# A change to a kernel

A Trainium2 kernel in Tile. Each change is traced through the code before it is run; then its result is given, and at the end why.

## The inputs

From the reference program:

~~~python
D_MODEL = 1024
BATCH = 1
SEQ = 256
DEPTH = 1
CONV_DIM = 512
CONV_GROUPS = 8
CONV_K = 3
HGRN_HEADS = 4
HGRN_DK = 128
HGRN_DV = 128
HGRN_FDIM = HGRN_HEADS * HGRN_DK
HGRN_VDIM = HGRN_HEADS * HGRN_DV
CHUNK = 32
N_BRANCH = 2
IN_COL_SIZES = (CONV_DIM, CONV_DIM, CONV_DIM,
                HGRN_FDIM, HGRN_FDIM, HGRN_FDIM, HGRN_VDIM, HGRN_VDIM,
                D_MODEL, D_MODEL)
IN_COLS = 3 * CONV_DIM + 3 * HGRN_FDIM + 2 * HGRN_VDIM + N_BRANCH * D_MODEL
N_EXPERTS = 32
TOP_K = 4
D_FF = D_MODEL
SWIGLU_ALPHA = 1.702
SWIGLU_LIMIT = 7.0
MOE_BLOCK = 256
DN_ALPHA = (2.0 * DEPTH) ** 0.25
DN_BETA = (8.0 * DEPTH) ** -0.25
LN_EPS = 1e-5
RMS_EPS = 1e-6
kernel_name = "hybrid_conv_hgrn2_moe_deepnorm_encoder"
_drawn_inputs = setup_inputs
def setup_inputs(seed: int = 0) -> dict:
    key = jax.random.key(seed)
    ks = jax.random.split(key, 20)
    f32 = jnp.float32
    def nrm(k, shape, s):
        return jax.random.normal(k, shape, f32) * s
    return {
        "x": nrm(ks[0], (BATCH, SEQ, D_MODEL), 1.0),
        "w_in": nrm(ks[1], (DEPTH, D_MODEL, IN_COLS), D_MODEL ** -0.5),
        "conv_w": nrm(ks[2], (DEPTH, CONV_K, CONV_DIM), CONV_K ** -0.5),
        "p_a": nrm(ks[3], (DEPTH, CONV_DIM, D_MODEL), CONV_DIM ** -0.5),
        "hgrn_lb_logits": nrm(ks[4], (2, DEPTH + 1, HGRN_FDIM), 0.3),
        "hgrn_norm_w": 1.0 + nrm(ks[5], (DEPTH, HGRN_VDIM), 0.02),
        "p_b": nrm(ks[6], (DEPTH, HGRN_VDIM, D_MODEL), HGRN_VDIM ** -0.5),
        "w_o": nrm(ks[7], (DEPTH, D_MODEL, D_MODEL), D_MODEL ** -0.5 * DN_BETA),
        "ln1_g": 1.0 + nrm(ks[8], (DEPTH, D_MODEL), 0.02),
        "ln1_b": nrm(ks[9], (DEPTH, D_MODEL), 0.02),
        "w_router": nrm(ks[10], (DEPTH, D_MODEL, N_EXPERTS), D_MODEL ** -0.5),
        "b_router": nrm(ks[11], (DEPTH, N_EXPERTS), 0.01),
        "w1": nrm(ks[12], (DEPTH, N_EXPERTS, D_MODEL, 2 * D_FF), D_MODEL ** -0.5),
        "b1": nrm(ks[13], (DEPTH, N_EXPERTS, 2 * D_FF), 0.01),
        "w2": nrm(ks[14], (DEPTH, N_EXPERTS, D_FF, D_MODEL), D_FF ** -0.5 * DN_BETA),
        "b2": nrm(ks[15], (DEPTH, N_EXPERTS, D_MODEL), 0.01),
        "ln2_g": 1.0 + nrm(ks[16], (DEPTH, D_MODEL), 0.02),
        "ln2_b": nrm(ks[17], (DEPTH, D_MODEL), 0.02),
    }
def setup_inputs(seed=0):
    import zlib
    import numpy as np
    out = dict(_drawn_inputs(seed))
    spreads = {}
    factors = {'hgrn_lb_logits': 5.659,
     'hgrn_norm_w': 8.0,
     'b_router': 3.28,
     'b1': 8.0,
     'b2': 8.0,
     'ln2_g': 2.857,
     'ln2_b': 2.874}
    for name, (base, spread) in spreads.items():
        noise = np.random.default_rng([zlib.crc32(name.encode()), seed]).standard_normal(out[name].shape)
        drawn = base * np.exp(spread * noise) if base else spread * noise
        out[name] = __import__('jax').numpy.asarray(drawn.astype(out[name].dtype))
    for name, factor in factors.items():
        out[name] = (out[name] * factor).astype(out[name].dtype)
    return out
~~~

## The kernel

This version passes the check below. Parts that the changes do not touch are left out, as marked.

~~~python
from contextlib import ExitStack
import concourse.bass as bass
import concourse.tile as tile
from concourse import mybir
from concourse._compat import with_exitstack
from concourse.bass import ds
from concourse.masks import make_identity
F32 = mybir.dt.float32
BF16 = mybir.dt.bfloat16
I32 = mybir.dt.int32
U32 = mybir.dt.uint32
F32R = mybir.dt.float32r
AF = mybir.ActivationFunctionType
OP = mybir.AluOpType
AX = mybir.AxisListType
P = 128
T = 256
NT = T // P
DM = 1024
NK = DM // P
NH = 4
CH = 32
NCH = T // CH
NE = 32
TOPK = 4
DFF = 1024
CAP = 64
OFF = 1024.0
NA, NB, NC_, ND = 4, 9, 4, 4
DN_ALPHA = 2.0 ** 0.25
LIMIT = 7.0
SW_ALPHA = 1.702
LN_EPS = 1e-5
RMS_EPS = 1e-6
@with_exitstack
def encoder(ctx: ExitStack, tc: tile.TileContext, x, w_in, conv_w, p_a, lbl, norm_w, p_b, w_o, ln1_g, ln1_b,
# ... lines 37 to 40 left out
    w_r, w1, b1, w2, b2 = w_r[0], w1[0], b1[0], w2[0], b2[0]
    out = out[0]
    mm = nc.tensor.matmul
    H2 = 2 * P
    const = ctx.enter_context(tc.tile_pool(name="const", bufs=1))
    psum = ctx.enter_context(tc.tile_pool(name="psum", bufs=4, space=bass.MemoryType.PSUM))
    chunks_a = ctx.enter_context(tc.tile_pool(name="chunks_a", bufs=NA, side="right"))
    mix_ctx = ExitStack()
    m1 = mix_ctx.enter_context(tc.tile_pool(name="operands", bufs=1))
    sp = mix_ctx.enter_context(tc.tile_pool(name="split", bufs=3))
    m2_ctx = ExitStack()
    mp = m2_ctx.enter_context(tc.tile_pool(name="mixer", bufs=1))
    rt = ctx.enter_context(tc.tile_pool(name="routing", bufs=1, side="right"))
    chunks_b = ctx.enter_context(tc.tile_pool(name="chunks_b", bufs=NB, side="right"))
    chunks_c = ctx.enter_context(tc.tile_pool(name="chunks_c", bufs=NC_, side="right"))
    def bank(tag, name):
        return psum.tile([P, 512], F32, name=name, tag=tag, bufs={"a": 3, "b": 5}[tag])
    def rows_chunk(src, k, pool=chunks_a, cuts=1):
        ck = pool.tile([P, 2048], F32, name="ck")
        if k == 1:
            nc.sync.dma_start(ck, src)
            return ck
        v, src = ck.rearrange("p (k f) -> p k f", k=k), src.rearrange("(k p) f -> p k f", p=P)
        for i in range(cuts):
            ks = slice(i * k // cuts, (i + 1) * k // cuts)
            nc.sync.dma_start(v[:, ks], src[:, ks])
        return v
    xs = const.tile([P, NT, DM], F32, name="xs")
    nc.sync.dma_start(xs[:, 0, :], x[0:P, :])
    nc.sync.dma_start(xs[:, 1, :], x[P:T, :])
    xh = m1.tile([P, NK, T], F32R, name="xh", tag="xh")
    xl = m1.tile([P, NK, T], F32R, name="xl", tag="xl")
    yah = m1.tile([P, 4, T], F32R, name="yah", tag="yah")
    yal = m1.tile([P, 4, T], F32R, name="yal", tag="yal")
    ybh = m1.tile([P, 4, T], F32R, name="ybh", tag="ybh")
    ybl = m1.tile([P, 4, T], F32R, name="ybl", tag="ybl")
    NR = 64
    rows = mp.tile([NR, P], F32, name="rows")
    def load_rows():
        nc.sync.dma_start(rows[0:16, :], lbl.rearrange("a l (h d) -> (a l h) d", d=P))
        nc.sync.dma_start(rows[16:28, :], conv_w.rearrange("k (j d) -> (k j) d", d=P))
        nc.sync.dma_start(rows[28:32, :], norm_w.rearrange("a (h d) -> (a h) d", d=P))
        nc.sync.dma_start(rows[32:40, :], ln1_g.rearrange("a (k d) -> (a k) d", d=P))
        nc.sync.dma_start(rows[40:48, :], ln1_b.rearrange("a (k d) -> (a k) d", d=P))
        nc.sync.dma_start(rows[48:56, :], ln2_g.rearrange("a (k d) -> (a k) d", d=P))
        nc.sync.dma_start(rows[56:64, :], ln2_b.rearrange("a (k d) -> (a k) d", d=P))
    ident = const.tile([P, P], F32, name="ident")
    make_identity(nc, ident)
    mhalf = const.tile([P, 2], F32, name="mhalf")
    nc.vector.memset(mhalf, -0.5)
    seg = mp.tile([P, 2 * T], F32, name="seg")
    nc.vector.memset(seg, 1.0)
    nc.vector.memset(seg.rearrange("p (c t) -> p c t", t=CH)[:, :, 0:1], 0.0)
    smask_f = mp.tile([P, 2, NT, CH], F32, name="smask_f")
# ... lines 95 to 101 left out
    smask = mp.tile([P, 2, NT, CH], U32, name="smask")
    nc.vector.tensor_copy(smask, smask_f)
    tri = const.tile([P, P], BF16, name="tri")
# ... lines 105 to 109 left out
    ones_sq = const.tile([P, P], BF16, name="ones_sq")
    nc.vector.memset(ones_sq, 1.0)
    iota_e = const.tile([P, NE], F32, name="iota_e")
    nc.gpsimd.iota(iota_e, pattern=[[1, NE]], base=0, channel_multiplier=0, allow_small_or_imprecise_dtypes=True)
    iota_s = const.tile([P, CAP], F32, name="iota_s")
    nc.gpsimd.iota(iota_s, pattern=[[1, CAP]], base=-int(OFF), channel_multiplier=0,
                   allow_small_or_imprecise_dtypes=True)
    ones_row = const.tile([1, P], F32, name="ones_row")
    nc.vector.memset(ones_row, 1.0)
    stack = const.tile([P, NE], F32, name="stack")
# ... lines 120 to 122 left out
    sel = const.tile([96, NE], BF16, name="sel")
    nc.vector.tensor_copy(sel, stack[0:96, :])
    cols = const.tile([P, NR], F32, name="cols")
# ... lines 126 to 128 left out
    g1c, b1c, g2c, b2c = cols[:, 32:40], cols[:, 40:48], cols[:, 48:56], cols[:, 56:64]
    lb = mp.tile([P, 2, NH], F32, name="lb")
    oml = mp.tile([P, 2, NH], F32, name="oml")
    noml = mp.tile([P, 2, NH], F32, name="noml")
    def constants():
# ... lines 134 to 137 left out
        lmax = mp.tile([P, 2, NH], F32, name="lmax")
        nc.vector.tensor_max(lmax, lg4[:, :, 0], lg4[:, :, 1])
        lex = mp.tile([P, 2, 2, NH], F32, name="lex")
# ... lines 141 to 144 left out
        lsum = mp.tile([P, 2, NH], F32, name="lsum")
# ... lines 146 to 151 left out
    def mm3(dst, pairs, start, stop):
        todo = [(st[a], mv[b]) for a, b in ((0, 0), (0, 1), (1, 0)) for st, mv in pairs]
        for i, (st, mv) in enumerate(todo):
            mm(dst, st, mv, start=start and i == 0, stop=stop and i == len(todo) - 1, skip_group_check=True)
    def two_parts(hi, lo, src):
        nc.scalar.copy(hi, src)
        nc.vector.tensor_tensor(lo, src, hi, op=OP.subtract)
    assert (NB, NC_) == (9, 4)
    hold_c = [chunks_c.tile([P, 2048], F32, name="ck") for _ in range(NC_)]
# ... lines 161 to 166 left out
    hold = [chunks_b.tile([P, 2048], F32, name="ck") for _ in range(NB)]
# ... lines 168 to 170 left out
    kt = lf
# ... lines 172 to 175 left out
    gs = mp.tile([P, 2, 2, NCH], F32, name="gs")
    gr = mp.tile([P, 2, 2, NCH], F32, name="gr")
    vs = rt.tile([P, 2, NT, 2, P], F32, name="v", tag="xg")
    cfs = rt.tile([P, 2, 2, NT, CH], F32, name="cf", tag="oneh", bufs=2)
    ybs = [rt.tile([P, NT, P], F32, name="yb", tag=t, bufs=n) for t, n in (("oneh", 2), ("oh", 1))]
# ... lines 181 to 183 left out
    op_, held = [], []
    steps, loads, loaded = [], [], []
    later, tasks, parts, last_use = [], [], {}, {}
    def add_load(load):
        loads.append(load)
        return len(loads) - 1
    def add_step(ck, view, shape, products, after=None, tiles=None):
        last_use[ck] = len(steps)
        steps.append((ck, view, shape, products, after, tiles))
    def load_on(n):
        while len(loaded) < len(loads) and (len(loaded) < NA or last_use[len(loaded) - NA] < n):
            loaded.append(loads[len(loaded)]())
    def split(n):
        ck, view, shape, _, _, tiles = steps[n]
        src = view(loaded[ck])
        if tiles:
            hi, lo = tiles()
        else:
            hi = sp.tile([P] + shape, F32R, name="hi")
            lo = sp.tile([P] + shape, F32R, name="lo")
        nc.scalar.copy(hi, src)
        nc.vector.tensor_tensor(lo, src, hi, op=OP.subtract)
        parts[n] = (hi, lo)
    ahead, PF = [], [8, 10, 26, 29, 34, 37, 39, 40, 42, 43, 47, 53, 58, 58]
    pools = {"a": chunks_a, "b": chunks_b, "c": chunks_c}
    ring = "b" * NB + "c" * NC_ + "a" * NA + "d" * ND
    turn = [0]
    def slot():
        turn[0] += 1
        return pools[ring[(turn[0] - 1) % len(ring)]]
    def load_w1_part(e, k):
        return rows_chunk(w1[e, k * P:(k + 1) * P, :], 1, slot())
    def load_w2_part(e, q):
        return rows_chunk(w2[e, 2 * q * P:(2 * q + 2) * P, :], 2, slot())
    def load_ahead():
        e, j = divmod(len(ahead), NK + 4)
        ahead.append(load_w1_part(e, j) if j < NK else load_w2_part(e, j - NK))
    def run(first, last):
        for n in range(first, last):
# ... lines 223 to 232 left out
            for i in range(2):
# ... lines 234 to 236 left out
                for t in list(tasks):
                    if n + i / 2 >= t[0] and (2 * n + i) % t[2] == 0 and next(t[1], "end") == "end":
                        tasks.remove(t)
    def project(c0, after, natural=False):
        state = {}
        def half(h):
            def products(w, i):
                if h == 0 and i == 0:
                    state["ps"] = bank("a", "pj").rearrange("p (i f) -> p i f", i=2)
                pv = state["ps"]
                s = slice(i * P, (i + 1) * P)
                if natural:
                    pairs = [((xh[:, k, s], xl[:, k, s]), (w[0][:, k - 4 * h, :], w[1][:, k - 4 * h, :]))
                             for k in range(4 * h, 4 * h + 4)]
                else:
                    pairs = [((w[0][:, k - 4 * h, s], w[1][:, k - 4 * h, s]), (xh[:, k, :], xl[:, k, :]))
                             for k in range(4 * h, 4 * h + 4)]
                mm3(pv[:, i, :], pairs, h == 0 and i == 0, h == 1)
            return products
        ck = add_load(lambda: rows_chunk(w_in[:, c0:c0 + H2], NK, cuts=2 if c0 == 1536 else 1))
# ... lines 257 to 259 left out
    def got_q(p):
        def f(ps):
            hs = slice(2 * p, 2 * p + 2)
            nc.scalar.activation(qT[:, hs, :], ps, AF.Sigmoid)
            later.append(lambda: nc.vector.tensor_mul(qT[:, hs, :], qT[:, hs, :], ps))
        return f
    def got_f(p, d):
        def f(ps):
            nc.scalar.activation(sig[p][:, d], ps, AF.Sigmoid)
        return f
    def got_i(p):
        def f(ps):
            nc.scalar.copy(vs[:, p], ps.rearrange("p n (h e) -> p n h e", h=2))
        return f
# ... lines 274 to 300 left out
        at = lambda i: [dec[:, d].rearrange("p (h c t) -> p h c t", h=2, t=CH)[:, :, :, i if d == 0 else CH - 1 - i]
                        for d in range(2)]
# ... lines 303 to 313 left out
        nc.scalar.activation(flat(kt), flat(xx), AF.Exp, scale=-1.0)
# ... lines 315 to 323 left out
    def head(h):
        p, h2 = h // 2, h % 2
        v, qp, dg, kn, S, yb = vs[:, p], xxs[p], dgs[:, h2], kns[:, h2], Ss[h2], ybs[h2]
# ... lines 327 to 347 left out
        for tt in range(NT):
# ... lines 349 to 368 left out
        for tt in range(NT):
# ... lines 370 to 377 left out
        ss = mp.tile([P, NT], F32, name="ss", bufs=2)
        for tt in range(NT):
# ... lines 380 to 382 left out
        rs = mp.tile([P, NT], F32, name="rs", bufs=2)
        nc.gpsimd.tensor_tensor(rs, ss, mhalf[:, 0:NT], op=OP.pow)
        yield
        for tt in range(NT):
# ... lines 387 to 389 left out
        for tt in range(NT):
# ... lines 391 to 396 left out
    def got_c(p):
        def f(ps):
            nc.scalar.copy(cc, ps)
            nc.gpsimd.memset(z[:, :, 0:1], 0.0)
            nc.gpsimd.memset(z[:, :, T + 1:T + 2], 0.0)
        return f
    def got_h(p):
        def f(ps):
            nc.vector.tensor_mul(z[:, :, 1:T + 1], cc, ps)
            def conv():
                for i in range(2):
                    j = 2 * p + i
                    nc.scalar.activation(cc[:, i], z[:, i, 0:T], AF.Copy, scale=taps[:, 0, j:j + 1])
                    for n in (1, 2):
                        nc.vector.scalar_tensor_tensor(cc[:, i], z[:, i, n:n + T], taps[:, n, j:j + 1], cc[:, i],
                                                       op0=OP.mult, op1=OP.add)
            later.append(conv)
        return f
    def got_b(p):
        def f(ps):
            nc.vector.tensor_mul(cc, cc, ps)
            later.append(lambda: two_parts(yah[:, 2 * p:2 * p + 2, :], yal[:, 2 * p:2 * p + 2, :], cc))
        return f
    def got_g(p):
        def f(ps):
            hs = slice(2 * p, 2 * p + 2)
            nc.scalar.activation(gwT[:, hs, :], ps, AF.Sigmoid)
            def silu():
                for i in range(2):
                    h = 2 * p + i
                    nc.vector.scalar_tensor_tensor(gwT[:, h, :], gwT[:, h, :], nw[:, h:h + 1], ps[:, i, :],
                                                   op0=OP.mult, op1=OP.mult)
            later.append(silu)
        return f
    def got_gate(q, i):
        return lambda ps: nc.scalar.activation(sg[q][:, i], ps, AF.Sigmoid)
    wr = const.tile([P, NK, NE], F32, name="wr")
    br_col = mp.tile([NE, 1], F32, name="br_col")
    bsp = const.tile([96, 2 * DM], BF16, name="bsp")
    rrow = const.tile([P, 2, NE], F32, name="rrow")
    def load_small():
        nc.sync.dma_start(wr, w_r.rearrange("(k p) e -> p k e", p=P))
        nc.sync.dma_start(br_col, b_r.rearrange("a e -> e a"))
        yield
    def biases():
        def load(src):
            bf = half_of(8, len(bfs) % 2)[0:96]
            for r in range(3):
                nc.sync.dma_start(bf[r * NE:(r + 1) * NE, :], src)
            return bf
# ... lines 447 to 459 left out
    def router_constants():
# ... lines 461 to 467 left out
        rcol = mp.tile([P, 2], F32, name="rcol")
# ... lines 469 to 482 left out
        def products(wp, jj):
            if jj == 0:
                state["ps"] = bank("a", "ab").rearrange("p (i t) -> p i t", i=2)
            s = slice(jj * P, (jj + 1) * P)
            mm3(state["ps"][:, jj, :], [((wp[0][:, k, s], wp[1][:, k, s]), (yh[:, k, :], yl[:, k, :]))
                                        for k in range(4)], jj == 0, True)
        def after():
            nc.vector.tensor_mul(sg[q][:, i], sg[q][:, i], state["ps"])
            if i:
                nc.vector.tensor_tensor(sg[q][:, 0], sg[q][:, 0], sg[q][:, 1], op=OP.add)
                two_parts(mxh[:, 2 * q:2 * q + 2, :], mxl[:, 2 * q:2 * q + 2, :], sg[q][:, 0])
        add_step(branch_ck[i], lambda ck: ck[:, :, (q % 2) * H2:(q % 2 + 1) * H2], [4, H2], products, after)
    branch_ck = {}
    def out_step(k):
        if k % 2 == 0:
            branch_ck["o"] = add_load(lambda: rows_chunk(w_o[k * P:(k + 2) * P, :], 2))
        def products(w, tt):
            if k >= 4:
                if tt:
                    held.append((k, w))
                return
            if k == 0 and tt == 0:
                op_.extend([bank("b", f"op{n}{i}") for i in range(2)] for n in range(NT))
            for i in range(2):
                c, s = slice(i * 512, (i + 1) * 512), slice(tt * P, (tt + 1) * P)
                mm3(op_[tt][i], [((mxh[:, k, s], mxl[:, k, s]), (w[0][:, c], w[1][:, c]))], k == 0, False)
        tiles = None
        if k >= 6:
            tags = ("yah", "yal") if k == 6 else ("ybh", "ybl")
            tiles = lambda: [m1.tile([P, 1024], F32R, name=f"wo{k}{i}", tag=t) for i, t in enumerate(tags)]
# ... lines 513 to 539 left out
    ENG = {mybir.EngineType.SP, mybir.EngineType.PE, mybir.EngineType.Activation, mybir.EngineType.DVE,
           mybir.EngineType.Pool}
    with tc.manual_schedule(engines=ENG):
# ... lines 543 to 546 left out
        for tt in range(NT):
# ... lines 548 to 555 left out
        mxh = m1.tile([P, NK, T], F32R, name="mxh", tag="xh")
        mxl = m1.tile([P, NK, T], F32R, name="mxl", tag="xl")
# ... lines 558 to 560 left out
    run(n_br + 4, n_br + NK)
    def wo_part(tt, i, part):
        c, s = slice(i * 512, (i + 1) * 512), slice(tt * P, (tt + 1) * P)
        for k, w in part:
            mm3(op_[tt][i], [((mxh[:, k, s], mxl[:, k, s]), (w[0][:, c], w[1][:, c]))], False, k == NK - 1)
    def moe_tile(n):
        shape, dt, bufs = {"g": ([P, 512], F32, 1), "s": ([P, 512], F32, 1), "a": ([P, 512], F32, 1),
                           "aT": ([P, 4, P], F32, 1), "gT": ([P, 2, NT, P], F32, 1),
                           "ys0": ([P, 512], F32, 1), "ys1": ([P, 512], F32, 1),
                           "gated": ([P, NT, 3, CAP], F32, 1), "xg": ([P, NK, 2 * CAP], F32, 1),
                           "oneh": ([P, NT, 2, CAP], F32, 2)}[n]
        return (rt if n in ("xg", "oneh") else ep).tile(shape, dt, name=n, tag=n, bufs=bufs)
    def swiglu(gl, ln):
        g, s, a = moe_tile("g"), moe_tile("s"), moe_tile("a")
        nc.vector.tensor_scalar(g, gl, LIMIT, None, op0=OP.min)
        nc.scalar.activation(s, g, AF.Sigmoid, scale=SW_ALPHA)
        nc.vector.tensor_tensor(g, g, s, op=OP.mult)
        nc.vector.tensor_scalar(a, ln, LIMIT, -LIMIT, op0=OP.min, op1=OP.max)
        nc.vector.scalar_tensor_tensor(a, a, 1.0, g, op0=OP.add, op1=OP.mult)
        return a
    def bias_mm(dst, e, lo, n=512, start=True, **kw):
        mm(dst, sel[:, e:e + 1].to_broadcast([96, CAP]), bsp[:, lo:lo + n], start=start, stop=False, **kw)
    def first_layer(e, xg, c1, aT=None):
        e2 = e % 2
        hb = [bank("a", f"hb{i}") for i in range(2)]
        for i in range(2):
            for ct in range(2):
                bias_mm(hb[i][ct * 64:(ct + 1) * 64, :], e, i * DFF + ct * 512)
        yield
        for k, i in [(k, i) for k in range(NK - 2) for i in range(2)] + [(k, i) for i in range(2) for k in (6, 7)]:
            if (k, i) == (2, 0):
                yield
            for ct in range(2):
                lo = i * DFF + ct * 512
                mm(hb[i][ct * 64:(ct + 1) * 64, :], xg[:, k, e2 * CAP:(e2 + 1) * CAP], c1[k][:, lo:lo + 512],
                   start=False, stop=k == NK - 1)
        a = swiglu(hb[0], hb[1])
        yield
        tp = bank("a", "atp")
        for j in range(4):
            nc.tensor.transpose(tp[:, j * P:(j + 1) * P], a[:, j * P:(j + 1) * P], ident)
        if aT is None:
            aT = moe_tile("aT")
        nc.scalar.copy(aT, tp.rearrange("p (j s) -> p j s", j=4))
        yield aT
    def norm_factors(stats, tag):
        nf = rt.tile([P, 4], F32, name=f"nf{tag}")
        mu, var, ve, rs = (nf[:, i:i + 1] for i in range(4))
        nc.vector.bn_aggr(nf[:, 0:2], stats)
        nc.vector.tensor_scalar(ve, var, LN_EPS, None, op0=OP.add)
        nc.gpsimd.tensor_tensor(rs, ve, mhalf[:, 0:1], op=OP.pow)
        return mu, rs
    zn = xs
    msk = rt.tile([P, NT, NE], BF16, name="msk")
    mx = rt.tile([P, NT, 8], F32, name="mx")
    oh = rt.tile([P, NT * TOPK, NE], F32, name="oh", tag="oh")
    pos = const.tile([P, NT, NE], F32, name="pos")
    oneh0 = moe_tile("oneh")
    g0 = [None, None]
    def gather0(tt, ks=range(NK)):
        for k in ks:
            if tt == 0 and k % 4 == 0:
                g0[k // 4] = bank("b", f"g0{k}")
            mm(g0[k // 4][:, k % 4 * P:(k % 4 + 1) * P], zn[:, tt, k * P:(k + 1) * P],
               oneh0[:, tt].rearrange("p e s -> p (e s)"), start=tt == 0 and k % 4 == 0, stop=tt == 1,
               skip_group_check=True)
    def route(tt):
        hT = rt.tile([P, NK, P], F32, name="hT", tag="xg")
        st = rt.tile([P, 2, 6], F32, name=f"st1{tt}")
        for i in range(2):
            s = slice(i * 512, (i + 1) * 512)
            nc.vector.scalar_tensor_tensor(zn[:, tt, s], xs[:, tt, s], DN_ALPHA, op_[tt][i], op0=OP.mult, op1=OP.add)
            nc.vector.bn_stats(st[:, i, :], zn[:, tt, s])
            if i:
                mu, rs = norm_factors(st, f"1{tt}")
                nm = rt.tile([P, 2], F32, name=f"nm{tt}")
                nc.vector.tensor_scalar(nm[:, 0:1], mu, -1.0, None, op0=OP.mult)
            yield
            tp = bank("a", "htp")
            for k4 in range(4):
                k = i * 4 + k4
                nc.tensor.transpose(tp[:, k4 * P:(k4 + 1) * P], zn[:, tt, k * P:(k + 1) * P], ident)
            nc.scalar.copy(hT[:, i * 4:i * 4 + 4, :], tp.rearrange("p (k t) -> p k t", k=4))
            if i == 0:
                yield
        yield
        rp = bank("a", "rp")
        for k in range(NK):
            g = k % 4
            mm(rp[g * NE:(g + 1) * NE, 0:P], wr[:, k, :], hT[:, k, :], start=k < 4, stop=k >= 4)
        r4 = rt.tile([P, P], F32, name="r4")
        nc.vector.tensor_copy(r4, rp[:, 0:P])
        nc.vector.tensor_scalar(nm[:, 1:2], nm[:, 0:1], rs, None, op0=OP.mult)
        yield
        lp = bank("a", "lp")[:, 0:NE]
        mm(lp, r4, stack, start=True, stop=True)
        lg = rt.tile([P, NE], F32, name="lg")
        nc.vector.scalar_tensor_tensor(lg, rrow[:, 1, :], nm[:, 0:1], lp, op0=OP.mult, op1=OP.add)
        nc.vector.scalar_tensor_tensor(lg, lg, rs, rrow[:, 0, :], op0=OP.mult, op1=OP.add)
        for i in range(2):
            s = slice(i * 512, (i + 1) * 512)
            nc.scalar.activation(zn[:, tt, s], zn[:, tt, s], AF.Identity, bias=nm[:, 1:2], scale=rs)
        ix = rt.tile([P, 8], U32, name="ix")
        nc.vector.max(mx[:, tt, :], lg)
        nc.vector.max_index(ix, mx[:, tt, :], lg)
        ixf = rt.tile([P, TOPK], F32, name="ixf")
        nc.vector.tensor_copy(ixf, ix[:, 0:TOPK])
        oht = oh[:, tt * TOPK:(tt + 1) * TOPK, :]
        nc.vector.tensor_tensor(oht, iota_e[:, None, :].to_broadcast([P, TOPK, NE]),
                                ixf[:, :, None].to_broadcast([P, TOPK, NE]), op=OP.is_equal)
        with nc.allow_low_precision("zeros and ones"):
            nc.vector.tensor_reduce(msk[:, tt, :], oht.rearrange("p k e -> p e k"), axis=AX.X, op=OP.add)
        yield
        pp = bank("a", "pp")[:, 0:NE]
        if tt:
            mm(pp, ones_sq, msk[:, 0, :], start=True, stop=False)
        mm(pp, tri, msk[:, tt, :], start=tt == 0, stop=True)
        nc.vector.tensor_copy(pos[:, tt, :], pp)
        nc.vector.tensor_tensor(oneh0[:, tt], iota_s[:, None, :].to_broadcast([P, 2, CAP]),
                                pos[:, tt, 0:2, None].to_broadcast([P, 2, CAP]), op=OP.is_equal)
        yield
    with tc.manual_schedule(engines={mybir.EngineType.PE, mybir.EngineType.DVE}):
        r0, r1 = route(0), route(1)
        wo_part(0, 0, held)
# ... lines 685 to 712 left out
    def gathered(gp, xg, kk):
        for k4 in range(4):
            k = 4 * kk + k4
            src = gp[:, k4 * P:(k4 + 1) * P]
            if kk:
                nc.scalar.activation(xg[:, k, :], src, AF.Identity, bias=b1c[:, k:k + 1], scale=g1c[:, k:k + 1])
            else:
                nc.vector.tensor_scalar(xg[:, k, :], src, g1c[:, k:k + 1], b1c[:, k:k + 1], op0=OP.mult, op1=OP.add)
    mix_ctx.close()
    ep = ctx.enter_context(tc.tile_pool(name="experts", bufs=1, reuse_waits="tile"))
    pools["d"] = ctx.enter_context(tc.tile_pool(name="chunks_d", bufs=ND, side="right", reuse_waits="tile"))
    acc = ep.tile([P, NT, DM], F32, name="acc")
# ... lines 725 to 727 left out
    gt = const.tile([P, NT, NE], F32, name="gt")
    gov = const.tile([P, NT, NE], F32, name="gov")
    over_i = const.tile([1, 1], I32, name="over_i")
    def gates():
        e4 = rt.tile([P, NT, TOPK], F32, name="e4")
        nc.vector.tensor_tensor(e4, mx[:, :, 0:TOPK], mx[:, :, 0:1].to_broadcast([P, NT, TOPK]), op=OP.subtract)
        nc.scalar.activation(e4, e4, AF.Exp)
        s4 = rt.tile([P, NT], F32, name="s4")
        nc.vector.tensor_reduce(s4, e4, axis=AX.X, op=OP.add)
        nc.vector.reciprocal(s4, s4)
        nc.vector.tensor_tensor(e4, e4, s4[:, :, None].to_broadcast([P, NT, TOPK]), op=OP.mult)
        nc.vector.tensor_tensor(oh, oh, e4.rearrange("p n k -> p (n k)")[:, :, None].to_broadcast([P, NT * TOPK, NE]),
                                op=OP.mult)
        nc.vector.tensor_reduce(gt, oh.rearrange("p (n k) e -> p n e k", n=NT), axis=AX.X, op=OP.add)
        nc.vector.scalar_tensor_tensor(gov, pos, float(CAP) - OFF, gt, op0=OP.is_ge, op1=OP.mult)
        cnt = bank("a", "cnt")
        for tt in range(NT):
            mm(cnt[0:1, 0:NE], ones_sq[:, 0:1], msk[:, tt, :], start=tt == 0, stop=tt == NT - 1)
        over = rt.tile([1, 2], F32, name="over")
        nc.vector.tensor_reduce(over[:, 0:1], cnt[0:1, 0:NE], axis=AX.X, op=OP.max)
        nc.vector.tensor_scalar(over[:, 1:2], over[:, 0:1], float(CAP), None, op0=OP.is_gt)
        nc.vector.tensor_copy(over_i, over[:, 1:2])
    def load_w1(e):
        return [load_w1_part(e, k) if i >= n_ahead else ahead[i] for k, i in ((k, e * 12 + k) for k in range(NK))]
    def load_w2(e):
        return [load_w2_part(e, q) if i >= n_ahead else ahead[i] for q, i in ((q, e * 12 + NK + q) for q in range(4))]
    n_ahead = len(ahead)
    def row_b(cols_, half):
        ps = bank("b", "row_b")
        for k4 in range(4):
            k = half * 4 + k4
            mm(ps[:, k4 * P:(k4 + 1) * P], cols_[:, k:k + 1].to_broadcast([P, P]), ident, start=True, stop=True)
        return ps
    def places(g):
        es = slice(2 * g, 2 * g + 2)
        oneh = moe_tile("oneh")
        nc.vector.tensor_tensor(oneh, iota_s[:, None, None, :].to_broadcast([P, NT, 2, CAP]),
                                pos[:, :, es, None].to_broadcast([P, NT, 2, CAP]), op=OP.is_equal)
        return oneh
    def gather(oneh):
        xg = moe_tile("xg")
        for kk in range(2):
            gp = bank("a", "gthp")
            for k4 in range(4):
                k = 4 * kk + k4
                for tt in range(NT):
                    mm(gp[:, k4 * P:(k4 + 1) * P], zn[:, tt, k * P:(k + 1) * P],
                       oneh[:, tt].rearrange("p e s -> p (e s)"), start=tt == 0, stop=tt == NT - 1)
            gathered(gp, xg, kk)
        return xg
    def weighted(g, oneh):
        es = slice(2 * g, 2 * g + 2)
        gated = moe_tile("gated")
        nc.vector.tensor_tensor(gated[:, :, 0:2], oneh, gt[:, :, es, None].to_broadcast([P, NT, 2, CAP]), op=OP.mult)
        nc.vector.tensor_copy(gated[:, :, 2], gated[:, :, 0])
        return gated
    def scatter_weights(gated):
        tp = bank("b", "gtp").rearrange("p (o n t) -> p o n t", o=2, n=NT)
        for tt in range(NT):
            for o in range(2):
                nc.tensor.transpose(tp[:, o, tt, :], gated[:, tt, o:o + 2].rearrange("p e s -> p (e s)"), ident)
        gT = moe_tile("gT")
        nc.scalar.copy(gT, tp)
        return gT
    def second_layer(e, y, aT, c2, kts=range(NK)):
        for kt in kts:
            hh, j = kt // 4, kt % 4
            for half in range(2):
                ct = half ^ (e % 2)
                mm(y[half][ct * 64:(ct + 1) * 64, :], aT[:, j, hh * 64:(hh + 1) * 64],
                   c2[kt // 2][:, kt % 2, half * 512:(half + 1) * 512], start=kt == 0, stop=kt == NK - 1)
    def outputs(y):
        ys = [moe_tile("ys0"), moe_tile("ys1")]
        for half in range(2):
            nc.scalar.copy(ys[half], y[half])
        return ys
    def combine(g, ys, gT, part):
        for tt, half in [(tt, half) for tt in range(NT) for half in range(2)][part]:
            cb = bank("b", "cb")
            mm(cb, gT[:, half, tt, :], ys[half], start=True, stop=True)
            s = slice(half * 512, (half + 1) * 512)
            if g == 0:
                nc.vector.tensor_copy(acc[:, tt, s], cb)
            else:
                nc.vector.tensor_add(acc[:, tt, s], acc[:, tt, s], cb)
    b2r = ep.tile([NE, DM], F32, name="b2r")
    nc.scalar.dma_start(b2r, b2)
    gmT = ep.tile([NE, T], F32, name="gmT")
    def gates_across():
        gm = rt.tile([P, NT, NE], F32, name="gm", tag="r4")
        nc.vector.tensor_sub(gm, gt, gov)
        tp = bank("b", "gmtp")
        for tt in range(NT):
            nc.tensor.transpose(tp[0:NE, tt * P:(tt + 1) * P], gm[:, tt, :], ident)
        nc.vector.tensor_copy(gmT, tp[0:NE, 0:T])
    def residual(i):
        s = slice(i * 512, (i + 1) * 512)
        g_b, b_b = row_b(g1c, i), row_b(b1c, i)
        for tt in range(NT):
            t = moe_tile("sa"[tt])
            nc.vector.tensor_tensor(t, zn[:, tt, s], g_b, op=OP.mult)
            nc.vector.tensor_tensor(t, t, b_b, op=OP.add)
            nc.vector.scalar_tensor_tensor(acc[:, tt, s], t, DN_ALPHA, acc[:, tt, s], op0=OP.mult, op1=OP.add)
        for tt in range(NT):
            bb = bank("b", "bb")
            mm(bb, gmT[:, tt * P:(tt + 1) * P], b2r[:, s], start=True, stop=True)
            nc.vector.tensor_add(acc[:, tt, s], acc[:, tt, s], bb)
    LAST = NE // 2 - 1
    before = None
    with tc.manual_schedule(engines=ENG):
        for g in range(LAST):
            oneh, xg = nxt
            y = [bank("b", f"y{i}") for i in range(2)] if g == 0 else None
            for e in (2 * g, 2 * g + 1):
                c1, c2 = load_w1(e), load_w2(e)
                if e % 2:
                    gated, oneh1 = weighted(g, oneh), places(g + 1)
                f = first_layer(e, xg, c1) if e else f0
                for _ in range(3 if e else 2):
                    next(f)
                if e % 2:
                    nxt = oneh1, gather(oneh1)
                elif e:
                    combine(*before, slice(0, 3))
                else:
                    gates()
                aT = next(f)
                if e % 2:
                    gT = scatter_weights(gated)
                elif e:
                    combine(*before, slice(3, 4))
                    y = [bank("b", f"y{i}") for i in range(2)]
                second_layer(e, y, aT, c2)
                if e == 0:
                    gates_across()
                if e in (8, 10):
                    residual(e // 2 - 4)
            before = g, outputs(y), gT
    ea, eb_ = NE - 2, NE - 1
    oneh, xg = nxt
    c1a, c1b, c2a = load_w1(ea), load_w1(eb_), load_w2(ea)
    CW = (128,) * 4
    c2b = []
    src = w2[eb_].rearrange("(k p) (h f) -> p k h f", p=P, h=2)
    lo = 0
    for cw in CW:
        nk = 2048 // (2 * cw)
        views = []
        for k0 in range(0, NK, nk):
            assert ring[turn[0] % len(ring)] != "a"
            ck = slot().tile([P, 2048], F32, name="ck").rearrange("p (k h f) -> p k h f", k=nk, h=2)
            for k in range(0, nk, 4):
                for half in range(2):
                    nc.sync.dma_start(ck[:, k:k + 4, half, :], src[:, k0 + k:k0 + k + 4, half, lo:lo + cw])
            views += [ck[:, k] for k in range(nk)]
        c2b.append(views)
        lo += cw
    assert "a" not in [ring[(turn[0] + i) % len(ring)] for i in range(2)]
    gb2, ys = (slot().tile([P, 2048], F32, name="ck").rearrange("p (i f) -> p i f", i=2) for _ in range(2))
    ya, aTa = [bank("b", "ya")] * 2, ys[:, 0, 512:1024].rearrange("p (j s) -> p j s", j=4)
    pieces = [slice(sum(CW[:c]), sum(CW[:c + 1])) for c in range(len(CW))]
    fa, fb = first_layer(ea, xg, c1a, aTa), first_layer(eb_, xg, c1b)
    with tc.manual_schedule(engines=ENG):
        gated = weighted(LAST, oneh)
        for _ in range(3):
            next(fa)
        combine(*before, slice(0, 4))
        gT = scatter_weights(gated)
        for j, cols_ in enumerate((g2c, b2c)):
            for i in range(2):
                nc.scalar.copy(gb2[:, j, i * 512:(i + 1) * 512], row_b(cols_, i))
        next(fb)
        next(fb)
        next(fa)
        next(fb)
        second_layer(ea, ya, aTa, c2a, range(4))
        aTb = next(fb)
        second_layer(ea, ya, aTa, c2a, range(4, NK))
        for half in range(2):
            h = slice(half * 64, (half + 1) * 64)
            nc.scalar.copy(ys[h, half, 0:512], ya[half][h, :])
    more = nc.values_load(over_i[0:1, 0:1], min_val=0, max_val=1)
    with tc.If(more > 0):
        with tc.For_i(0, NE, 1) as e:
            gcol = ep.tile([P, NT, 1], F32, name="gcol")
            nc.vector.tensor_copy(gcol, gov[:, :, ds(e, 1)])
            def bias(src, lo, dst):
                r = ep.tile([1, 512], F32, name="br", tag="g")
                nc.sync.dma_start(r, src[ds(e, 1), lo:lo + 512])
                mm(dst, ones_row, r, start=True, stop=False)
            for tt in range(NT):
                hT2 = rt.tile([P, NK, P], F32, name="hT2", tag="xg")
                for kk in range(2):
                    tp = bank("a", "rhtp")
                    for k4 in range(4):
                        k = kk * 4 + k4
                        nc.tensor.transpose(tp[:, k4 * P:(k4 + 1) * P], zn[:, tt, k * P:(k + 1) * P], ident)
                    gathered(tp, hT2, kk)
                hb = [bank("b", f"rb{i}") for i in range(4)]
                for i in range(4):
                    bias(b1, i * 512, hb[i])
                for k in range(NK):
                    ck = rows_chunk(w1[ds(e, 1), k * P:(k + 1) * P, :].rearrange("a p f -> (a p) f"), 1)
                    for i in range(4):
                        mm(hb[i], hT2[:, k, :], ck[:, i * 512:(i + 1) * 512], start=False, stop=k == NK - 1)
                aT2 = rt.tile([P, NK, P], F32, name="aT2", tag="xg")
                for ct in range(2):
                    a = swiglu(hb[ct], hb[2 + ct])
                    tp = bank("a", "ratp")
                    for j in range(4):
                        nc.tensor.transpose(tp[:, j * P:(j + 1) * P], a[:, j * P:(j + 1) * P], ident)
                    nc.scalar.copy(aT2[:, ct * 4:ct * 4 + 4, :], tp.rearrange("p (j s) -> p j s", j=4))
                yb = [bank("a", f"ryb{i}") for i in range(2)]
                for i in range(2):
                    bias(b2, i * 512, yb[i])
                for q in range(4):
                    ck = rows_chunk(w2[ds(e, 1), 2 * q * P:(2 * q + 2) * P, :].rearrange("a p f -> (a p) f"), 2)
                    for k2 in range(2):
                        for i in range(2):
                            mm(yb[i], aT2[:, 2 * q + k2, :], ck[:, k2, i * 512:(i + 1) * 512], start=False,
                               stop=q == 3 and k2 == 1)
                for i in range(2):
                    s = slice(i * 512, (i + 1) * 512)
                    nc.vector.scalar_tensor_tensor(acc[:, tt, s], yb[i], gcol[:, tt, :], acc[:, tt, s], op0=OP.mult,
                                                   op1=OP.add)
    st2 = [ep.tile([P, 8, 6], F32, name=f"st2{tt}") for tt in range(NT)]
    def last_layer(c, kts):
        cs = pieces[c]
        for half in range(2):
            h = slice((1 - half) * 64, (2 - half) * 64)
            if kts[0] == 0:
                yb[c].append(bank("b", "yb")[:, 0:CW[c]])
        for kt in kts:
            for half in range(2):
                h = slice((1 - half) * 64, (2 - half) * 64)
                mm(yb[c][half][h, :], aTb[:, kt % 4, kt // 4 * 64:(kt // 4 + 1) * 64], c2b[c][kt][:, half, :],
                   start=kt == 0, stop=kt == NK - 1)
    def last_rows(c):
        nc.scalar.copy(ys[64:P, 0, pieces[c]], yb[c][0][64:P, :])
        nc.vector.tensor_copy(ys[0:64, 1, pieces[c]], yb[c][1][0:64, :])
    def last_combine(c):
        cs, final = pieces[c], c == len(CW) - 1
        for tt in range(NT):
            if not final:
                cb = bank("a", "cbc").rearrange("p (h f) -> p h f", h=2)[:, :, 0:CW[c]]
            else:
                cb = cbs[tt]
            for half in range(2):
                mm(cb[:, half, :], gT[:, half, tt, :], ys[:, half, cs], start=half == 0 and not final, stop=True,
                   skip_group_check=True)
            av = halves[tt][:, :, cs]
            if not final:
                nc.vector.tensor_add(av, av, cb)
            for half in range(2):
                for b in range(0, CW[c], P):
                    nc.vector.bn_stats(st2[tt][:, half * 4 + (cs.start + b) // P, :],
                                       (cb if final else av)[:, half, b:b + P])
            if final:
                nc.scalar.copy(av, cb)
    def last_sum():
        for tt in range(NT):
            cb = bank("a", "cbc").rearrange("p (h f) -> p h f", h=2)[:, :, 0:CW[-1]]
            for half in range(2):
                mm(cb[:, half, :], ident, halves[tt][:, half, pieces[-1]], start=half == 0, stop=False,
                   skip_group_check=True)
            cbs.append(cb)
    yb, cbs = [[] for _ in CW], []
    halves = [acc[:, tt, :].rearrange("p (h f) -> p h f", h=2) for tt in range(NT)]
    def first_pass(tt, s):
        nc.vector.scalar_tensor_tensor(o[tt][:, s], o[tt][:, s], nf[:, 0, tt:tt + 1], gb2[:, 0, s], op0=OP.subtract,
                                       op1=OP.mult)
    def second_pass(tt, s):
        nc.vector.scalar_tensor_tensor(o[tt][:, s], o[tt][:, s], nf[:, 3, tt:tt + 1], gb2[:, 1, s], op0=OP.mult,
                                       op1=OP.add)
        nc.sync.dma_start(out[tt * P:(tt + 1) * P, s], o[tt][:, s])
    with tc.manual_schedule(engines=ENG):
        last_layer(0, range(NK))
        for c in range(1, len(CW) + 1):
            last_rows(c - 1)
            if c < len(CW):
                last_layer(c, range(4))
            last_combine(c - 1)
            if c < len(CW):
                last_layer(c, range(4, NK))
            if c == len(CW) - 2:
                last_sum()
        o = [acc[:, tt, :] for tt in range(NT)]
        nf = ep.tile([P, 4, NT], F32, name="nf2")
        for tt in range(NT):
            nc.vector.bn_aggr(nf[:, 0:2, tt], st2[tt])
        nc.vector.tensor_scalar(nf[:, 2, :], nf[:, 1, :], LN_EPS, None, op0=OP.add)
        nc.gpsimd.tensor_tensor(nf[:, 3, :], nf[:, 2, :], mhalf, op=OP.pow)
        SP_ = 576
        work = [(0, slice(0, 512)), (0, slice(512, 1024)), (1, slice(0, SP_))]
        first_pass(*work[0])
        nc.vector.tensor_scalar(nf[:, 2, 1:2], nf[:, 0, 1:2], nf[:, 3, 1:2], -1.0, op0=OP.mult, op1=OP.mult)
        s, n = slice(SP_, 1024), o[1][:, SP_:]
        nc.scalar.activation(n, n, AF.Identity, bias=nf[:, 2, 1:2], scale=nf[:, 3, 1:2])
        nc.gpsimd.tensor_tensor(n, n, gb2[:, 0, s], op=OP.mult)
        nc.gpsimd.tensor_tensor(n, n, gb2[:, 1, s], op=OP.add)
        nc.scalar.dma_start(out[P:T, s], n)
        for i, w in enumerate(work):
            if i < 2:
                first_pass(*work[i + 1])
            second_pass(*w)
_INS = ["x", "w_in", "conv_w", "p_a", "hgrn_lb_logits", "hgrn_norm_w", "p_b", "w_o", "ln1_g", "ln1_b",
        "w_router", "b_router", "w1", "b1", "w2", "b2", "ln2_g", "ln2_b"]
_OUTS = [((1, 256, 1024), "float32")]
def kernel(**inputs):
    import numpy as _np
    import concourse.bacc as _bacc
    import concourse.tile as _tile
    from concourse import mybir as _mybir
    from concourse.bass_utils import run_bass_kernel_spmd as _run
    nc = _bacc.Bacc("TRN2", target_bir_lowering=False, num_devices=1, dynamic_dma_scratch_size=1024)
    arrays, args = {}, []
    for name in _INS:
        a = _np.ascontiguousarray(inputs[name])
        arrays[f"in_{name}_dram"] = a
        args.append(nc.dram_tensor(f"in_{name}_dram", a.shape, _mybir.dt.from_np(a.dtype), kind="ExternalInput").ap())
    for i, (shape, dtype) in enumerate(_OUTS):
        dt = _mybir.dt.from_np(_np.dtype(dtype))
        args.append(nc.dram_tensor(f"out_{i}_dram", shape, dt, kind="ExternalOutput").ap())
    with _tile.TileContext(nc) as tc:
        encoder(tc, *args)
    r = _run(nc, [arrays], core_ids=[0])
    got = tuple(r.results[0][f"out_{i}_dram"] for i in range(len(_OUTS)))
    return got[0]
~~~

## The check

Each version is built for the chip and then run in the instruction-level simulator with its race detector on. The run must end, and the outputs must be finite and agree with the reference within bounds. A version can fail by a data race, a semaphore race, a deadlock, NaN or inf, wrong values, a read of memory that it has not written, or a refusal by the build. The simulator fills memory that was never written with NaN and refuses most reads of bytes that still belong to an earlier tile. Tile gives a tile its slot at its first write; tiles of one tag take their slots in the order in which the code first writes them, while other ready work may be reordered; a deadlock over slots is found when the kernel is built.

## Change 1, to the kernel above

~~~diff
--- before.py
+++ after.py
@@ -862,50 +862,35 @@
                     gates_across()
                 if e in (8, 10):
                     residual(e // 2 - 4)
+                if e == 99:
+                    more = nc.values_load(over_i[0:1, 0:1], min_val=0, max_val=1)
             before = g, outputs(y), gT
     ea, eb_ = NE - 2, NE - 1
     oneh, xg = nxt
-    c1a, c1b, c2a = load_w1(ea), load_w1(eb_), load_w2(ea)
-    CW = (128,) * 4
+    c1a = load_w1(ea)
+    gb2, ys = (slot().tile([P, 2048], F32, name="ck").rearrange("p (i f) -> p i f", i=2) for _ in range(2))
+    c1b, c2a = load_w1(eb_), load_w2(ea)
+    assert "a" not in [ring[(turn[0] + i) % len(ring)] for i in range(-4, 4)]
     c2b = []
-    src = w2[eb_].rearrange("(k p) (h f) -> p k h f", p=P, h=2)
-    lo = 0
-    for cw in CW:
-        nk = 2048 // (2 * cw)
-        views = []
-        for k0 in range(0, NK, nk):
-            assert ring[turn[0] % len(ring)] != "a"
-            ck = slot().tile([P, 2048], F32, name="ck").rearrange("p (k h f) -> p k h f", k=nk, h=2)
-            for k in range(0, nk, 4):
-                for half in range(2):
-                    nc.sync.dma_start(ck[:, k:k + 4, half, :], src[:, k0 + k:k0 + k + 4, half, lo:lo + cw])
-            views += [ck[:, k] for k in range(nk)]
-        c2b.append(views)
-        lo += cw
-    assert "a" not in [ring[(turn[0] + i) % len(ring)] for i in range(2)]
-    gb2, ys = (slot().tile([P, 2048], F32, name="ck").rearrange("p (i f) -> p i f", i=2) for _ in range(2))
+    for q in range(4):
+        c2b.append(rows_chunk(w2[eb_, 2 * q * P:(2 * q + 2) * P, :], 2, slot(), cuts=2 if q == 3 else 1))
     ya, aTa = [bank("b", "ya")] * 2, ys[:, 0, 512:1024].rearrange("p (j s) -> p j s", j=4)
-    pieces = [slice(sum(CW[:c]), sum(CW[:c + 1])) for c in range(len(CW))]
     fa, fb = first_layer(ea, xg, c1a, aTa), first_layer(eb_, xg, c1b)
     with tc.manual_schedule(engines=ENG):
+        for j, cols_ in enumerate((g2c, b2c)):
+            for i in range(2):
+                nc.scalar.copy(gb2[:, j, i * 512:(i + 1) * 512], row_b(cols_, i))
         gated = weighted(LAST, oneh)
         for _ in range(3):
             next(fa)
         combine(*before, slice(0, 4))
         gT = scatter_weights(gated)
-        for j, cols_ in enumerate((g2c, b2c)):
-            for i in range(2):
-                nc.scalar.copy(gb2[:, j, i * 512:(i + 1) * 512], row_b(cols_, i))
         next(fb)
         next(fb)
         next(fa)
         next(fb)
-        second_layer(ea, ya, aTa, c2a, range(4))
+        second_layer(ea, ya, aTa, c2a, range(2))
         aTb = next(fb)
-        second_layer(ea, ya, aTa, c2a, range(4, NK))
-        for half in range(2):
-            h = slice(half * 64, (half + 1) * 64)
-            nc.scalar.copy(ys[h, half, 0:512], ya[half][h, :])
     more = nc.values_load(over_i[0:1, 0:1], min_val=0, max_val=1)
     with tc.If(more > 0):
         with tc.For_i(0, NE, 1) as e:
@@ -950,86 +935,61 @@
                     s = slice(i * 512, (i + 1) * 512)
                     nc.vector.scalar_tensor_tensor(acc[:, tt, s], yb[i], gcol[:, tt, :], acc[:, tt, s], op0=OP.mult,
                                                    op1=OP.add)
-    st2 = [ep.tile([P, 8, 6], F32, name=f"st2{tt}") for tt in range(NT)]
-    def last_layer(c, kts):
-        cs = pieces[c]
+    yb = [bank("a", "yb") for _ in range(2)]
+    st2 = [ep.tile([P, 2, 6], F32, name=f"st2{tt}") for tt in range(NT)]
+    nf = [ep.tile([P, 4], F32, name=f"nf2{tt}") for tt in range(NT)]
+    cbs = []
+    rows_of = lambda odd, half: slice((half ^ odd) * 64, ((half ^ odd) + 1) * 64)
+    def sum_so_far(tt):
+        cbs.append([bank("b", "cb") for _ in range(2)])
         for half in range(2):
-            h = slice((1 - half) * 64, (2 - half) * 64)
-            if kts[0] == 0:
-                yb[c].append(bank("b", "yb")[:, 0:CW[c]])
-        for kt in kts:
+            mm(cbs[tt][half], ident, acc[:, tt, half * 512:(half + 1) * 512], start=True, stop=False,
+               skip_group_check=True)
+    def join(tt, odd, cs=slice(0, 512)):
+        for half in range(2):
+            h = rows_of(odd, half)
+            mm(cbs[tt][half][:, cs], gT[h, half, tt, :], ys[h, half, cs], start=False, stop=odd == 1,
+               skip_group_check=True)
+    def first_pass(tt, half):
+        s = slice(half * 512, (half + 1) * 512)
+        nc.vector.scalar_tensor_tensor(acc[:, tt, s], cbs[tt][half], nf[tt][:, 0:1], gb2[:, 0, s], op0=OP.subtract,
+                                       op1=OP.mult)
+    def second_pass(tt, half):
+        s = slice(half * 512, (half + 1) * 512)
+        nc.vector.scalar_tensor_tensor(acc[:, tt, s], acc[:, tt, s], nf[tt][:, 3:4], gb2[:, 1, s], op0=OP.mult,
+                                       op1=OP.add)
+        (nc.sync if half else nc.scalar).dma_start(out[tt * P:(tt + 1) * P, s], acc[:, tt, s])
+    with tc.manual_schedule(engines=ENG):
+        second_layer(ea, ya, aTa, c2a, range(2, 4))
+        sum_so_far(0)
+        second_layer(ea, ya, aTa, c2a, range(4, NK))
+        sum_so_far(1)
+        for half in range(2):
+            h = rows_of(0, half)
+            nc.scalar.copy(ys[h, half, 0:512], ya[half][h, :])
+        second_layer(eb_, yb, aTb, c2b, range(2))
+        join(0, 0)
+        second_layer(eb_, yb, aTb, c2b, range(2, 4))
+        join(1, 0)
+        second_layer(eb_, yb, aTb, c2b, range(4, NK))
+        for i in range(2):
+            cs = slice(i * 256, (i + 1) * 256)
+            nc.scalar.copy(ys[rows_of(1, 0), 0, cs], yb[0][rows_of(1, 0), cs])
+            nc.vector.tensor_copy(ys[rows_of(1, 1), 1, cs], yb[1][rows_of(1, 1), cs])
+        for tt in range(NT):
+            for i in range(2):
+                join(tt, 1, slice(i * 256, (i + 1) * 256))
+        for tt in range(NT):
             for half in range(2):
-                h = slice((1 - half) * 64, (2 - half) * 64)
-                mm(yb[c][half][h, :], aTb[:, kt % 4, kt // 4 * 64:(kt // 4 + 1) * 64], c2b[c][kt][:, half, :],
-                   start=kt == 0, stop=kt == NK - 1)
-    def last_rows(c):
-        nc.scalar.copy(ys[64:P, 0, pieces[c]], yb[c][0][64:P, :])
-        nc.vector.tensor_copy(ys[0:64, 1, pieces[c]], yb[c][1][0:64, :])
-    def last_combine(c):
-        cs, final = pieces[c], c == len(CW) - 1
-        for tt in range(NT):
-            if not final:
-                cb = bank("a", "cbc").rearrange("p (h f) -> p h f", h=2)[:, :, 0:CW[c]]
-            else:
-                cb = cbs[tt]
+                nc.vector.bn_stats(st2[tt][:, half, :], cbs[tt][half])
+            nc.vector.bn_aggr(nf[tt][:, 0:2], st2[tt])
+            nc.vector.tensor_scalar(nf[tt][:, 2:3], nf[tt][:, 1:2], LN_EPS, None, op0=OP.add)
+            nc.gpsimd.tensor_tensor(nf[tt][:, 3:4], nf[tt][:, 2:3], mhalf[:, 0:1], op=OP.pow)
+        for tt in range(NT):
             for half in range(2):
-                mm(cb[:, half, :], gT[:, half, tt, :], ys[:, half, cs], start=half == 0 and not final, stop=True,
-                   skip_group_check=True)
-            av = halves[tt][:, :, cs]
-            if not final:
-                nc.vector.tensor_add(av, av, cb)
+                first_pass(tt, half)
             for half in range(2):
-                for b in range(0, CW[c], P):
-                    nc.vector.bn_stats(st2[tt][:, half * 4 + (cs.start + b) // P, :],
-                                       (cb if final else av)[:, half, b:b + P])
-            if final:
-                nc.scalar.copy(av, cb)
-    def last_sum():
-        for tt in range(NT):
-            cb = bank("a", "cbc").rearrange("p (h f) -> p h f", h=2)[:, :, 0:CW[-1]]
-            for half in range(2):
-                mm(cb[:, half, :], ident, halves[tt][:, half, pieces[-1]], start=half == 0, stop=False,
-                   skip_group_check=True)
-            cbs.append(cb)
-    yb, cbs = [[] for _ in CW], []
-    halves = [acc[:, tt, :].rearrange("p (h f) -> p h f", h=2) for tt in range(NT)]
-    def first_pass(tt, s):
-        nc.vector.scalar_tensor_tensor(o[tt][:, s], o[tt][:, s], nf[:, 0, tt:tt + 1], gb2[:, 0, s], op0=OP.subtract,
-                                       op1=OP.mult)
-    def second_pass(tt, s):
-        nc.vector.scalar_tensor_tensor(o[tt][:, s], o[tt][:, s], nf[:, 3, tt:tt + 1], gb2[:, 1, s], op0=OP.mult,
-                                       op1=OP.add)
-        nc.sync.dma_start(out[tt * P:(tt + 1) * P, s], o[tt][:, s])
-    with tc.manual_schedule(engines=ENG):
-        last_layer(0, range(NK))
-        for c in range(1, len(CW) + 1):
-            last_rows(c - 1)
-            if c < len(CW):
-                last_layer(c, range(4))
-            last_combine(c - 1)
-            if c < len(CW):
-                last_layer(c, range(4, NK))
-            if c == len(CW) - 2:
-                last_sum()
-        o = [acc[:, tt, :] for tt in range(NT)]
-        nf = ep.tile([P, 4, NT], F32, name="nf2")
-        for tt in range(NT):
-            nc.vector.bn_aggr(nf[:, 0:2, tt], st2[tt])
-        nc.vector.tensor_scalar(nf[:, 2, :], nf[:, 1, :], LN_EPS, None, op0=OP.add)
-        nc.gpsimd.tensor_tensor(nf[:, 3, :], nf[:, 2, :], mhalf, op=OP.pow)
-        SP_ = 576
-        work = [(0, slice(0, 512)), (0, slice(512, 1024)), (1, slice(0, SP_))]
-        first_pass(*work[0])
-        nc.vector.tensor_scalar(nf[:, 2, 1:2], nf[:, 0, 1:2], nf[:, 3, 1:2], -1.0, op0=OP.mult, op1=OP.mult)
-        s, n = slice(SP_, 1024), o[1][:, SP_:]
-        nc.scalar.activation(n, n, AF.Identity, bias=nf[:, 2, 1:2], scale=nf[:, 3, 1:2])
-        nc.gpsimd.tensor_tensor(n, n, gb2[:, 0, s], op=OP.mult)
-        nc.gpsimd.tensor_tensor(n, n, gb2[:, 1, s], op=OP.add)
-        nc.scalar.dma_start(out[P:T, s], n)
-        for i, w in enumerate(work):
-            if i < 2:
-                first_pass(*work[i + 1])
-            second_pass(*w)
+                second_pass(tt, half)
 _INS = ["x", "w_in", "conv_w", "p_a", "hgrn_lb_logits", "hgrn_norm_w", "p_b", "w_o", "ln1_g", "ln1_b",
         "w_router", "b_router", "w1", "b1", "w2", "b2", "ln2_g", "ln2_b"]
 _OUTS = [((1, 256, 1024), "float32")]
~~~

### Trace

1. The hunks, in order.
 - Expert loop: adds `if e == 99: more = nc.values_load(...)`.
 - Tail loads: `gb2, ys` take ring slots between `c1a` and `c1b`. A new assert covers ring offsets -4..3. `c2b` becomes four ordinary `rows_chunk` parts. `CW` and `pieces` go.
 - First tail schedule: the `row_b` copies move to the front. `second_layer(ea, ...)` runs only `range(2)` before the If, and the copy of `ya` into `ys` leaves this block.
 - After the If: `yb` is two "a" banks, `cbs` four "b" banks. `sum_so_far`, `join`, new passes, new `st2` and `nf` tiles, and output DMAs on two queues.

2. `if e == 99`. The loop gives e = 0..29, so the body is never traced. `more` is still assigned after the tail schedule, before `tc.If(more > 0)`. No effect.

3. Ring positions. `ring` has 9 b (0-8), 4 c (9-12), 4 a (13-16), 4 d (17-20), 21 in all. Experts 0..29 take 30 × 12 = 360 turns, since `ahead` entries replace the same turn numbers. 360 mod 21 = 3.
 `c1a`: positions 3..10. `gb2`, `ys`: 11 and 12, both c. `c1b`: 13..20 (four a, four d). `c2a`: 0..3. Turn is then 382, position 4. The assert looks at 0..7, all b, so it holds. `c2b`: 4..7, all b.

4. Can the new slot order deadlock? In pool c, `gb2` and `ys` follow `c1a[6]` and `c1a[7]`. Their slots come from turns 347 and 348: the last w2 part of expert 28 and the first w1 part of expert 29, both read in the loop. No later tile of pool c follows.
 In pool b, `c2a[3]` reuses the position of `c1a[0]`, and `c2b[0..3]` those of `c1a[1..4]`. Those DMAs wait for `first_layer(ea)`. On the sync queue the order is `c1a`, `c1b`, `c2a`, `c2b`. `fa` and `fb` need only the first two, so no load they need stands behind the wait. `second_layer(ea, .., range(2))` needs `c2a[0]`, position 0, freed by expert 29. `c2a[3]` needs only `fa`. No cycle.

5. Pool a in the If. `rows_chunk(w1[ds(e, 1), ...])` takes `chunks_a`, four slots. `c1b[0..3]` now live there. Their last reader is `first_layer(eb_)`, finished at `aTb = next(fb)`, before the If. Nothing read after the If lies in pool a: `c2a`, `c2b`, `gb2`, `ys` are in b and c.

6. Contents of `c2b`. `rows_chunk(w2[eb_, 2qP:(2q+2)P], 2, ...)` gives `[P, 2, 1024]`. `second_layer` reads `c2[kt // 2][:, kt % 2, half * 512:...]`, the row block kt. With `cuts=2` for q = 3, `ks` is 0:1 then 1:2, so both rows are filled.

7. "b" banks, five slots. First writes: four `row_b`, four `cb` of `combine`, `gtp`, then `ya`. The two `y` banks of g = 14 are freed by `outputs(y)`. Each `row_b` is freed by its ACT copy. `ya` is now live across the If. Does the body still fit? It needs `hb = [bank("b", ...) for i in range(4)]`: 4 + 1 = 5. The second trip of tt reuses the four once `swiglu` has read them. After the If: `ya` + 2 + 2 = 5. It fits exactly, with no demand for a sixth.

8. "a" banks, three slots. The two `yb` come after `hb` and `atp` of both experts, and after `rhtp`, `ratp`, `ryb` of the body, all read. Two of three in use; nothing else asks for "a" later. The body's Python `yb` is rebound before use.

9. The partial sum in `ya` across the If. kt = 0 starts with `start=True`: half 0 on partitions 0-63, half 1 on 64-127 of one bank. The Trainium skill says that a start clears the bits of the bank only in the written quadrants, and that groups in different quadrants of one bank are independent. Between kt 1 and kt 2 the body's matmuls may run, but in other banks because `ya` keeps its slot. The bits then still say "accumulate" at kt = 2. Whether the builder objects to an open group at a branch is not visible; the hardware state is sound.

10. Other data live across the If. `aTb` is tag "aT"; the body writes tags "g", "s", "a", "gcol" and "xg". `xg` was last read by `fb`. `gT` is tag "gT". `aTa` lies in `ys[:, 0, 512:1024]`, whose tile no body line writes. `acc` is changed by the body and read afterwards by `sum_so_far`, so overflow contributions enter.

11. Rows and weights. `gated` holds e0, e1, e0; transposes at o = 0 give gT rows 0-63 = even, 64-127 = odd, and o = 1 the reverse.
 `rows_of(0, 0)` = 0:64 and `rows_of(0, 1)` = 64:128. Even expert: `ct = half`, so `ya` rows agree, and gT is even in both. `rows_of(1, 0)` = 64:128 and `rows_of(1, 1)` = 0:64. Odd expert: `ct = half ^ 1`, so `yb[0]` holds 64:128 and `yb[1]` 0:64; gT is odd in both. Each join adds exactly one expert.
 Reads of `ys`: even rows are written before `join(0, 0)`, odd rows before `join(tt, 1)`. No 64-row operand touches unwritten rows.

12. Accumulation in `cbs`. `sum_so_far` starts each bank over all 128 partitions and 512 columns with `ident` × acc, then every join has `start=False`. The last ones cover 0:256 and 256:512, so each column is added once. No second start hits these banks.

13. Row tiles. A join has K = 64, at partitions 0 or 64. Both are legal positions. The skill warns that TensorE writes from different row tiles into one bank at once collide. Does that occur? In `join(0, 0)` half 0 is row tile 0 into `cbs[0][0]`, half 1 row tile 64 into `cbs[0][1]`: separate banks. In `join(tt, 1)` one bank always receives the same row tile, for both pieces of columns.
 The opposing pair is `join(1, 0)` half 0 (rows 0) and `join(1, 1)` half 0 (rows 64), both into `cbs[1][0]`. Between them stand `second_layer(eb_, ..., range(4, NK))`, eight matmuls with K = 128 occupying all row groups, and the wait for the copies of `yb`. The skill says matmuls start and complete in program order. For `cbs[0]` the distance is larger. So the writes do not overlap; a detector that compares row tiles more bluntly remains a risk.

14. Engines against banks. ACT reads `yb[0]`, DVE `yb[1]`: different banks. `ya` is copied by ACT after kt = 7. DVE reads `cbs` after the joins, and the dependency is tracked per tile.

15. Norm. `bn_stats` takes 512 columns, two groups, as `route` does. `first_pass` has one PSUM tensor input, `cbs`, with `gb2` in SBUF. GpSimd sees only SBUF operands. (z − mu)·g, then ·rs + b, matches the norm. `second_pass` sends four blocks covering all of `out`, each after its own write. `gb2` is written in full by the moved copies; `g2c`, `b2c` are set long before.

16. Space: `st2` shrinks from 192 to 48 bytes each; `nf` is two tiles of 16 bytes. No concern.

17. Weighing. No certain fault appears. The riskiest new access is the 64-row accumulation into `cbs`, closed by the wait for the copies of `yb` between opposing row tiles. Second is `ya` held across the If, closed by 4 + 1 = 5 banks. The forecast is a pass, with a PSUM conflict report as the likeliest alternative.

Verdict before the run: it passes the check (chance of passing: 77 in 100).

### Result

The version deadlocked.

~~~text
DeadlockException: Deadlock detected!
Tile rb0_6664 (needed by I-6630, BassTileConditionalBlock from kernel.py::895) is waiting for a slot of tag 'b' of pool 'psum' (bufs=5); only 1 of that tag's slots is held (by ya_6457), but this control-flow block can't start until as many are free as its body uses.
If the tiles on a line above must be live at the same time, raise bufs= for their tag or give some of them another tag.
  line 1011, in kernel: with _tile.TileContext(nc) as tc:
~~~

## Trying a fix

The If block at line 895 waits for `rb0_6664` in tag 'b' (`bufs=5`); `ya_6457` holds the only occupied slot, leaving four free. The body calls `hb = [bank("b", f"rb{i}") for i in range(4)]` inside `for tt in range(NT)`, so it makes eight tiles and can use all five slots. Step 7 counted only four at a time. The block must have its slots before it starts, but `ya` is read last after it: a cycle. The change set this off with `second_layer(ea, ya, aTa, c2a, range(2))`, leaving `ya` open. The body must use at most four slots. Making the four tiles once per expert, outside the tt loop, does that and keeps the split sum; eight banks (3 + 5) leave no room for a sixth.

~~~diff
--- before.py
+++ after.py
@@ -901,4 +901,5 @@
                 nc.sync.dma_start(r, src[ds(e, 1), lo:lo + 512])
                 mm(dst, ones_row, r, start=True, stop=False)
+            hb = [bank("b", f"rb{i}") for i in range(4)]
             for tt in range(NT):
                 hT2 = rt.tile([P, NK, P], F32, name="hT2", tag="xg")
@@ -909,5 +910,4 @@
                         nc.tensor.transpose(tp[:, k4 * P:(k4 + 1) * P], zn[:, tt, k * P:(k + 1) * P], ident)
                     gathered(tp, hT2, kk)
-                hb = [bank("b", f"rb{i}") for i in range(4)]
                 for i in range(4):
                     bias(b1, i * 512, hb[i])
~~~

The body now has four 'b' tiles, so four free slots beside `ya` suffice. On the second trip each `bias` starts its bank afresh with `start=True`, and Tile makes that write wait for the `swiglu` reads. Tag 'a' is unchanged, and none of its tiles is live across the block. The remaining risks are a stricter count of the block's slots, the sum left open across the branch, and the untried 64-row joins after it. Chance of passing: 70 in 100.

The patched version passed the check.

The run confirms that four "b" tiles in the body fit beside `ya`; it was not run on a chip, and the pass does not show whether the branch was taken. The patch cures the fault, keeping the whole change. Given up is the fifth bank for the body. "The body must use at most four slots" holds only while `ya` stays open across the If. No other printed place needs mending.

## Why change 1 failed

The `tc.If(more > 0)` block is placed as one unit, and by the message it needs all the slots that its body uses before it starts. The message and the builds that passed fit one count: the tiles of a tag that the body makes as it is traced, with the Python loop over `tt` unrolled and the `For_i` body taken once, up to the tag's slots. The original kernel finished and copied `ya` before the If, which protected the same body there.

On a chip. The build stops while the instructions are being ordered, so no program exists and nothing reaches a chip.

The trace in hindsight. Step 7 went wrong, with "It needs `hb = [bank("b", ...) for i in range(4)]`: 4 + 1 = 5". It counted the tiles live together in one trip and let the second trip reuse those four slots, without asking how a control-flow block claims slots. Its count after the If, `ya` + 2 + 2 = 5, is true.

Step 9 followed `ya` across the If but asked only about its accumulation bits and an open group at a branch. Step 17 repeated "4 + 1 = 5 banks" as a closing line and ranked a PSUM conflict first among the risks. The patched version keeps both the open sum and the 64-row joins of step 13, and the check objected to neither. The ring arithmetic of steps 3 and 4 recounts correctly.

To carry over. When a change leaves a pooled tile that the block does not use live across a control-flow block such as `tc.If`, with its last readers behind it, count every tile of that tag that the traced body is the first to write, up to `bufs`, and see that as many slots are free beside the tiles held. Peak liveness inside the body is not enough, because the block waits for all the slots its body uses.
